# A change to a kernel

A Trainium2 kernel in raw Bass. Each change is traced through the code before it is run; then its result is given, and at the end why.

## The inputs

From the reference program:

~~~python
D_MODEL = 1024
BATCH = 1
SEQ = 512
DEPTH = 2
CHUNK = 64
QBLK = 128
FOX_HEADS = 8
FOX_HEAD_DIM = 64
FOX_WIDTH = FOX_HEADS * FOX_HEAD_DIM
DIFF_HEADS = 4
DIFF_HEAD_DIM = 64
DIFF_V_DIM = 2 * DIFF_HEAD_DIM
DIFF_WIDTH = DIFF_HEADS * DIFF_V_DIM
DIFF_QK_WIDTH = DIFF_HEADS * 2 * DIFF_HEAD_DIM
MIX_WIDTH = FOX_WIDTH + DIFF_WIDTH
IN_COLS = 3 * FOX_WIDTH + FOX_HEADS + 2 * DIFF_QK_WIDTH + DIFF_WIDTH
D_FF = 4 * D_MODEL
N_BUCKETS = 32
MAX_DISTANCE = 128
NORM_EPS = 1e-5
SUBLN_EPS = 1e-5
FORGET_BIAS_INIT = 4.0
kernel_name = "hymba_fox_diffattn_sqrelu_trunk"
_drawn_inputs = setup_inputs
def setup_inputs(seed: int = 0) -> dict:
    key = jax.random.key(seed)
    ks = jax.random.split(key, 16)
    nrm = jax.random.normal
    f32 = jnp.float32
    return {
        "x": nrm(ks[0], (BATCH, SEQ, D_MODEL), f32),
        "w_in": nrm(ks[1], (DEPTH, D_MODEL, IN_COLS), f32) * D_MODEL ** -0.5,
        "b_f": FORGET_BIAS_INIT + 0.1 * nrm(ks[2], (DEPTH, FOX_HEADS), f32),
        "lambda_q1": 0.1 * nrm(ks[3], (DEPTH, DIFF_HEAD_DIM), f32),
        "lambda_k1": 0.1 * nrm(ks[4], (DEPTH, DIFF_HEAD_DIM), f32),
        "lambda_q2": 0.1 * nrm(ks[5], (DEPTH, DIFF_HEAD_DIM), f32),
        "lambda_k2": 0.1 * nrm(ks[6], (DEPTH, DIFF_HEAD_DIM), f32),
        "subln_g": 1.0 + 0.02 * nrm(ks[7], (DEPTH, DIFF_V_DIM), f32),
        "w_out": nrm(ks[8], (DEPTH, MIX_WIDTH, D_MODEL), f32) * MIX_WIDTH ** -0.5,
        "norm_attn_g": 1.0 + 0.02 * nrm(ks[9], (DEPTH, D_MODEL), f32),
        "norm_mlp_g": 1.0 + 0.02 * nrm(ks[10], (DEPTH, D_MODEL), f32),
        "w_mlp_in": nrm(ks[11], (DEPTH, D_MODEL, D_FF), f32) * D_MODEL ** -0.5,
        "w_mlp_out": nrm(ks[12], (DEPTH, D_FF, D_MODEL), f32) * D_FF ** -0.5,
        "rel_bias_table": 0.5 * nrm(ks[13], (N_BUCKETS, DIFF_HEADS), f32),
        "final_norm_g": 1.0 + 0.02 * nrm(ks[14], (D_MODEL,), f32),
    }
def setup_inputs(seed=0):
    import zlib
    import numpy as np
    out = dict(_drawn_inputs(seed))
    spreads = {}
    factors = {'b_f': 57.48, 'subln_g': 4.457, 'final_norm_g': 8.363, 'norm_mlp_g': 4.686}
    for name, (base, spread) in spreads.items():
        noise = np.random.default_rng([zlib.crc32(name.encode()), seed]).standard_normal(out[name].shape)
        drawn = base * np.exp(spread * noise) if base else spread * noise
        out[name] = __import__('jax').numpy.asarray(drawn.astype(out[name].dtype))
    for name, factor in factors.items():
        out[name] = (out[name] * factor).astype(out[name].dtype)
    return out
~~~

## The kernel

This version passes the check below. Parts that the changes do not touch are left out, as marked.

~~~python
import math
from contextlib import ExitStack
import concourse.bass as bass
from concourse import mybir
F32 = mybir.dt.float32
F32R = mybir.dt.float32r
BF16 = mybir.dt.bfloat16
ACT = mybir.ActivationFunctionType
ALU = mybir.AluOpType
P = 128
D = 1024
S = 512
DEPTH = 2
FF = 4 * D
KT = D // P
HK = KT // 2
TT = S // P
HD = 64
FOX_HEADS = 8
DIFF_HEADS = 4
WIDTH = 512
N_BUCKETS = 32
CHUNK = 64
EPS = 1e-5
BIG = 1e30
COLS = 256
PK = 4
RING = 4
BIAS_L = 640
GROUPS = FF // D
GROUP_UNITS = 16
DIFF_V = 8
FOX_IN = 12
OUT_DIFF = 24
OUT_FOX = 32
MLP = 40
UNITS = MLP + GROUPS * GROUP_UNITS
PIECES = 96
GM, GN, SUBG, BF, LINIT, LSUB, LQ, WFF = 0, 8, 16, 17, 18, 19, 20, 20 + 4 * HD
NPAR = WFF + KT * FOX_HEADS
DIFF_STEPS, FOX_STEPS = 16, 32
STEPS = DIFF_STEPS + FOX_STEPS
SUBMAPS = 64
DRAIN = 4
PRS = 4
PRIMED = 4
POOL_PIECES = range(16, 32)
TAKEN = KT
NEWTON_STEPS, GATE_STEPS, LAM_STEPS, SUB_STEPS = 3, 4, 5, 4
def bank_of(u):
    return u % 2 if DIFF_V <= u < OUT_FOX else u % 4
def last_in_bank(u):
    if u < 4 or u >= MLP:
        return u - 4
    return max(i for i in range(u) if bank_of(i) == bank_of(u))
def first_piece(u):
    if u < OUT_DIFF:
        return u // 2 * 2
    if u < MLP:
        return OUT_DIFF + (u - OUT_DIFF) // 2
    return (u - (MLP - 32)) // 2 * 2
def pieces_after(u):
    if u % 2 == 0:
        return []
    n = first_piece(u) + RING
    return [n] if OUT_DIFF <= u < MLP else [n, n + 1]
def splits(layer, n, g=0):
    own = POOL_PIECES.stop - POOL_PIECES.start
    if n in POOL_PIECES:
        return layer * own + n - POOL_PIECES.start + 1
    return layer * (PIECES - own) + GROUP_UNITS * g + n + 1 - (own if n >= POOL_PIECES.stop else 0)
def share(i, turns, chunks):
    return range(i * chunks // turns, (i + 1) * chunks // turns)
def units_ending(i, turns, units, per_unit):
    return [u for n, u in enumerate(units) if (n + 1) * per_unit - 1 in share(i, turns, len(units) * per_unit)]
def submaps_of(s):
    if s < DIFF_STEPS:
        return [(2 * s + i, 2 * (s // 4) + i) for i in range(2)]
    return [(SUBMAPS // 2 + s - DIFF_STEPS, (s - DIFF_STEPS) // 4)]
def finished_tile(s):
    if s < DIFF_STEPS + DRAIN:
        return (s - DRAIN) // 4 if s >= DRAIN and (s - DRAIN) % 4 == 3 else None
    return None
def fox_tile(s):
    s -= DIFF_STEPS + DRAIN
    return DIFF_HEADS + s // 8 if s >= 0 and s % 8 == 7 else None
def has_scores(i, diff, lead):
    return i + lead < DIFF_STEPS + 2 if diff else i + lead < FOX_STEPS
def tile_after(s, diff):
    return finished_tile(s) if diff else fox_tile(s)
def turn_order():
    order = []
    for diff, first, count in ((True, 0, DIFF_STEPS), (False, DIFF_STEPS, FOX_STEPS)):
        for s in range(first, first + count + DRAIN):
            if s < first + count:
                order.append(("step", s))
            if tile_after(s, diff) is not None:
                order.append(("tile", tile_after(s, diff)))
    return order
TURNS = turn_order()
TURN_OF = {t: i for i, t in enumerate(TURNS)}
DIFF_TURNS, FOX_TURNS = DIFF_STEPS + DRAIN, FOX_STEPS + DRAIN
def build(nc, x_d, w_d, par_d, g0_d, gf_d, const_d, tab_d, onehot_d, out_d):
    with ExitStack() as ctx:
        cursor = [(nc.sbuf_base + 31) // 32 * 32]
        def sb(name, shape, dt=F32, at=None):
            size = 2 if dt == BF16 else 4
            for n in shape[1:]:
                size *= n
            place[name] = cursor[0] if at is None else at
            t = nc.alloc_sbuf_tensor_at(name, shape, dt, offset=place[name])
            if at is None:
                cursor[0] += (size + 31) // 32 * 32
            return t
        def sem(name):
            return ctx.enter_context(nc.semaphore(name))
# ... lines 117 to 129 left out
        def tiles_of(*spots):
            return [place[name] + 4 * S * t for name, tiles in spots for t in tiles]
        def act_tiles(*tiles):
            return [(name, [t]) for t in tiles for name in ("act_hi", "act_lo")]
# ... lines 134 to 170 left out
        bank = [ctx.enter_context(nc.psum_tensor(f"bank{i}", [P, S], F32)) for i in range(8)]
        SB, TB, OB = 2, 4, 6
        slip_scratch = nc.dram_tensor("slip_scratch", (DIFF_HEADS, P * BIAS_L), F32).ap()
        bias_scratch = nc.dram_tensor("bias_scratch", (P, DIFF_HEADS * S), F32).ap()
        decay_scratch = nc.dram_tensor("decay_scratch", (1, FOX_HEADS * S), F32).ap()
# ... lines 176 to 191 left out
        unit_taken = sem("unit_taken")
# ... lines 193 to 203 left out
        bias_masked = sem("bias_masked")
        stack_hi, stack_lo = sem("stack_hi"), sem("stack_lo")
        tab_ready, tab_used = sem("tab_ready"), sem("tab_used")
        wff_hi_ready, wff_lo_ready = sem("wff_hi_ready"), sem("wff_lo_ready")
# ... lines 208 to 222 left out
        o_out = sem("o_out")
        o_sq = sem("o_sq")
        sub_step, sub_ln, sub_exp, sub_ready = sem("sub_step"), sem("sub_ln"), sem("sub_exp"), sem("sub_ready")
        mix_hi, mix_lo = sem("mix_hi"), sem("mix_lo")
        fin_ready = sem("fin_ready")
        block = ctx.enter_context(nc.Block())
        def mix_tile(n):
            return HK + n if n < DIFF_HEADS else n - DIFF_HEADS
        def query_tiles(s, m):
            if s < DIFF_STEPS:
                return *stacked["diff"][m], dv, slice(s // 4 * P, s // 4 * P + P)
            return *stacked["fox"][m], fv, slice(m * HD, m * HD + HD)
        def is_stacked(u):
            return u < OUT_DIFF and u % FOX_IN < 8
        def scratch(u):
            return scr[:, u % 2, :] if u < FOX_IN else fv[:, 2 + u % 2, :]
        def stack_parts(u):
            parts, i = [], u % FOX_IN
            for m in (2 * (i % 4), 2 * (i % 4) + 1):
                q, k_hi, k_lo = stacked["diff" if u < FOX_IN else "fox"][m]
                own, other = (slice(0, HD), slice(HD, P))[::1 if m % 2 == 0 else -1]
                if i < 4:
                    parts.append((own, q[own, :], q[own, :], q[other, :]))
                else:
                    parts += [(own, k_hi[own, :], k_hi[rows, :], k_lo[rows, :]) for rows in (own, other)]
            return parts
        def stack_count(layer, u, n):
            i = u % FOX_IN
            return 48 * layer + u // FOX_IN * 24 + (2 * i if i < 4 else 8 + 4 * (i - 4)) + n
        def wait_split(engine, layer, n, g=0):
            if n in POOL_PIECES:
                engine.wait_ge(w_lo_pool, splits(layer, n))
            else:
                engine.wait_ge(w_lo_ready, splits(layer, n, g) + PRIMED)
        @block.sync
        def _(sp):
            def piece(layer, n, slot):
                sp.dma_start(raw[:, slot, :], w_d[bass.ds(layer * PIECES + n, 1), :, :].rearrange("o p c -> (o p) c")
                             ).then_inc(raw_in[slot], 16)
            def some_pieces(layer, a, b):
                for n in range(a, b):
                    wait_split(sp, layer, n - RING)
                    piece(layer, n, n % RING)
            def rings(layer, a, b):
                with sp.Fori(a // RING, b // RING) as ring:
                    for i in range(RING):
                        sp.wait_ge(w_lo_ready, splits(layer, a) + PRIMED + RING * ring + i - RING - a)
                        piece(layer, RING * ring + i, i)
            def head_bias(h):
                sp.dma_start(bias[:, h % 2, :], bias_scratch[:, h * S:(h + 1) * S]).then_inc(bias_in[h % 2], 16)
            with sp.Fori(0, DEPTH) as layer:
# ... lines 274 to 297 left out
                some_pieces(layer, 22, 30)
                sp.wait_ge(unit_done, UNITS * layer + OUT_DIFF)
                for a, b in ((2, 4), (4, FOX_HEADS)):
                    sp.dma_start(decay[:, a - 2:b - 2, :].rearrange("p h s -> p (h s)"),
# ... lines 302 to 310 left out
        def _(pe):
            def products(out, stationary, moving, first, last):
                (s_hi, s_lo), (m_hi, m_lo) = stationary, moving
                nc.tensor.matmul(out, s_hi, m_hi, start=first, stop=False)
                nc.tensor.matmul(out, s_hi, m_lo, start=False, stop=False)
                return nc.tensor.matmul(out, s_lo, m_hi, start=False, stop=last)
            def weights(su, kk, cols):
                slot = (first_piece(su) + kk // PK) % RING
                return w_hi[:, slot, kk % PK, cols], w_lo[:, slot, kk % PK, cols]
            def wait_bank(layer, u, before):
                pe.wait_ge(unit_taken, layer * UNITS + before + 1 + TAKEN)
            def one_k(layer, g, su, kk, act, kts):
                hi, lo = act
                if su % 2 == 0 and kk % PK == 0:
                    wait_split(pe, layer, first_piece(su) + kk // PK, g)
                cols = slice(su % 2 * P, su % 2 * P + P)
                return products(bank[bank_of(su)][:], weights(su, kk, cols), (hi[:, kts[kk], :], lo[:, kts[kk], :]),
                                kk == 0, kk == len(kts) - 1)
            def unit(layer, g, su, act, kts=range(KT), tile_wait=None):
                wait_bank(layer, su, last_in_bank(su) + GROUP_UNITS * g)
                for kk in range(len(kts)):
                    if tile_wait:
                        tile_wait(kk)
                    last = one_k(layer, g, su, kk, act, kts)
                    if kk == len(kts) - 1:
                        last.then_inc(unit_done, 1)
                    yield
            def side_by_side(layer, g, units, act, kts, tile_wait, before_last=None):
                for su in units:
                    wait_bank(layer, su, last_in_bank(su) + GROUP_UNITS * g)
                    for kk in range(len(kts) - 1):
                        if su == units[0]:
                            tile_wait(kk)
                        one_k(layer, g, su, kk, act, kts)
                if before_last:
                    before_last()
                tile_wait(len(kts) - 1)
                for su in units:
                    one_k(layer, g, su, len(kts) - 1, act, kts).then_inc(unit_done, 1)
            def v_unit(layer, u):
                wait_bank(layer, u, last_in_bank(u))
                for i in range(2):
                    tok = slice((2 * (u % 2) + i) * P, (2 * (u % 2) + i + 1) * P)
                    for kk in range(KT):
                        if u % 2 == 0 and i == 0 and kk % PK == 0:
                            wait_split(pe, layer, first_piece(u) + kk // PK)
                        last = products(bank[bank_of(u)][:, i * COLS:(i + 1) * COLS],
                                        (xg_hi[:, kk, tok], xg_lo[:, kk, tok]), weights(u, kk, slice(0, COLS)),
                                        kk == 0, kk == KT - 1)
                        if i == 1 and kk == KT - 1:
                            last.then_inc(unit_done, 1)
                        if kk % 2:
                            yield
            def whole(chunks):
                for _ in chunks:
                    pass
            def sum_of_squares(n_tiles):
                pe.wait_ge(const_in, 16 * 3)
                pe.wait_ge(x_sq, n_tiles)
                nc.tensor.matmul(bank[OB][:], ones[:], sq[:], start=True, stop=True).then_inc(ss_ready, 1)
            def scores(layer, s):
                n = (s % 4 + 1) * P
                if s == DIFF_STEPS:
                    pe.wait_ge(stack_lo, stack_count(layer, FOX_IN + 7, 4))
                for c, m in submaps_of(s):
                    q, k_hi, k_lo, _, _ = query_tiles(s, m)
                    if c >= 2:
                        pe.wait_ge(score_out, SUBMAPS * layer + c - 1)
                    out, fox = bank[SB + c % 2], s >= DIFF_STEPS
                    nc.tensor.matmul(out[:, 0:n], q[:, n - P:n], k_hi[:, 0:n], start=True, stop=False)
                    last = nc.tensor.matmul(out[:, 0:n], q[:, n - P:n], k_lo[:, 0:n], start=False, stop=not fox)
                    if fox:
                        last = nc.tensor.matmul(out[:, n - P:n], ident_b[:], mask_b[:], start=False, stop=True)
                    last.then_inc(score_ready, 1)
            def wait_transpose_bank(layer, t):
                if t >= 2:
                    kind, n = TURNS[t - 2]
                    if kind == "tile":
                        pe.wait_ge(mix_lo, 8 * layer + n + 1)
                    elif n < DIFF_STEPS:
                        pe.wait_ge(pt_diff, DIFF_STEPS * layer + n + 1)
                    else:
                        pe.wait_ge(pt_fox, FOX_STEPS * layer + n - DIFF_STEPS + 1)
            def transpose_probs(layer, s):
                c, t = submaps_of(s)[0][0], TURN_OF["step", s]
                wait_transpose_bank(layer, t)
                if s < DIFF_STEPS:
                    pe.wait_ge(mixed_maps, DIFF_STEPS * layer + s + 1)
                else:
                    pe.wait_ge(exp_ready, SUBMAPS * layer + c + 1)
                for i in range(s % 4 + 1):
                    cols = slice(i * P, (i + 1) * P)
                    last = nc.tensor.transpose(bank[TB + t % 2][:, cols], pr[:, c % PRS, cols], ident[:])
                last.then_inc(turn_ready, 1)
            def values(layer, s):
# ... lines 406 to 412 left out
                if s == DIFF_STEPS:
                    pe.wait_ge(unit_taken, layer * UNITS + OUT_DIFF + TAKEN)
                width = cols.stop - cols.start
                for kt in range(s % 4 + 1):
# ... lines 417 to 419 left out
            def transpose_outputs(layer, n):
                t = TURN_OF["tile", n]
                wait_transpose_bank(layer, t)
                if n < DIFF_HEADS:
                    pe.wait_ge(sub_ready, DIFF_HEADS * layer + n + 1)
                else:
                    pe.wait_ge(o_out, STEPS * layer + DIFF_STEPS + 8 * (n - DIFF_HEADS) + 8)
                for i in range(TT):
                    last = nc.tensor.transpose(bank[TB + t % 2][:, i * P:(i + 1) * P], outq[:, n % 2, i, :], ident[:])
                last.then_inc(turn_ready, 1)
            def attention(layer, first, count, lead, chunks, n_chunks):
                diff, turns = first == 0, count + DRAIN
                for i in range(turns):
                    s = first + i
                    todo = len(share(i, turns, n_chunks))
                    if has_scores(i, diff, lead):
                        scores(layer, s + lead)
# ... lines 437 to 455 left out
            with pe.Fori(0, DEPTH) as layer:
# ... lines 457 to 472 left out
                pe.wait_ge(unit_taken, layer * UNITS + DIFF_V + TAKEN)
                pe.wait_ge(stack_lo, stack_count(layer, 7, 4))
                scores(layer, 0)
                for u in range(DIFF_V + 2, FOX_IN):
                    whole(v_unit(layer, u))
                pe.wait_ge(unit_taken, layer * UNITS + FOX_IN + TAKEN)
                pe.wait_ge(decay_ready, layer + 1)
                def fox_in():
                    for u in range(FOX_IN, FOX_IN + 8):
                        yield from unit(layer, 0, u, xg)
                    for u in range(FOX_IN + 8, OUT_DIFF):
                        yield from v_unit(layer, u)
                attention(layer, 0, DIFF_STEPS, 1, fox_in(), 12 * KT)
                def out_diff():
                    for u in range(OUT_DIFF, OUT_FOX):
                        yield from unit(layer, 0, u, act, range(HK, KT), lambda kk: pe.wait_ge(mix_lo, 8 * layer + kk + 1))
                attention(layer, DIFF_STEPS, FOX_STEPS, 2, out_diff(), 8 * HK)
# ... lines 490 to 492 left out
                for u in range(OUT_FOX + 4, MLP):
                    whole(unit(layer, 0, u, act, range(HK)))
                def mlp_group(g, first):
                    side_by_side(layer, g, (MLP, MLP + 1), xg, range(KT),
                                 lambda kk: pe.wait_ge(unit_taken, layer * UNITS + OUT_FOX + kk + 1 + TAKEN),
                                 (lambda: sum_of_squares(16 * layer + 2 * KT)) if first else None)
                    for u in range(MLP + 2, MLP + 8):
                        whole(unit(layer, g, u, xg))
                    side_by_side(layer, g, (MLP + 8, MLP + 9), act, range(KT), lambda kk: pe.wait_ge(
                        unit_taken, layer * UNITS + MLP + GROUP_UNITS * g + kk + 1 + TAKEN))
                    for u in range(MLP + 10, MLP + 16):
                        whole(unit(layer, g, u, act))
# ... lines 505 to 509 left out
        def _(act):
            def piece(layer, n, g=0):
                slot = n % RING
                act.wait_ge(raw_in[slot], 16 * (layer * (PIECES // RING) + g * (GROUP_UNITS // RING) + n // RING + 1))
                nc.scalar.activation(w_hi[:, slot, :, :].rearrange("p k c -> p (k c)"), raw[:, slot, :], ACT.Copy
                                     ).then_inc(w_hi_ready, 1)
            def pieces(layer, u, g=0, last=False):
                todo = [n for n in pieces_after(u) if n not in POOL_PIECES and not (last and n >= 32 + GROUP_UNITS)]
                if todo:
                    act.wait_ge(unit_done, layer * UNITS + GROUP_UNITS * g + u + 1)
                for n in todo:
                    piece(layer, n, g)
            def scaled_x(m, count, gains):
                act.wait_ge(x_ready, count)
                nc.scalar.activation(xg_hi[:, m, :], x[:, m, :], ACT.Copy, scale=par[:, gains + m:gains + m + 1]).then_inc(x_hi, 1)
            def stack_high(layer, u):
                act.wait_ge(unit_taken, layer * UNITS + u + 1 + TAKEN)
                for own, _, hi, _ in stack_parts(u):
                    nc.scalar.activation(hi, scratch(u)[own, :], ACT.Copy).then_inc(stack_hi, 1)
            def rsqrt_of_sum(n):
                act.wait_ge(ss_ready, n)
                nc.scalar.activation(scr[:, 0, :], bank[OB][:], ACT.Ln, scale=1.0 / D, bias=eps[:]).then_inc(ln_ready, 1)
                act.wait_ge(ln_ready, n)
                nc.scalar.activation(scr[:, 0, :], scr[:, 0, :], ACT.Exp, scale=-0.5).then_inc(rexp_ready, 1)
            def softmax(layer, s):
                for c, _ in submaps_of(s):
                    n = (s % 4 + 1) * P
                    act.wait_ge(score_out, SUBMAPS * layer + c + 1)
                    nc.scalar.activation(pr[:, c % PRS, 0:n], pr[:, c % PRS, 0:n], ACT.Exp, scale=-1.0,
                                         bias=neg_max[:, c % 16:c % 16 + 1], accum_out=sums[:, c % 16:c % 16 + 1]
                                         ).then_inc(exp_ready, 1)
# ... lines 541 to 556 left out
            def mixed_hi(layer, n):
                t = TURN_OF["tile", n]
                act.wait_ge(turn_ready, len(TURNS) * layer + t + 1)
                src, dst = bank[TB + t % 2][:], act_hi[:, mix_tile(n), :]
                if n < DIFF_HEADS:
                    nc.scalar.activation(dst, src, ACT.Copy, scale=subg[:]).then_inc(mix_hi, 1)
                else:
                    nc.scalar.activation(dst, src, ACT.Copy).then_inc(mix_hi, 1)
            def sublayer_rsqrt(layer, n):
                act.wait_ge(sub_step, SUB_STEPS * (DIFF_HEADS * layer + n) + 1)
                nc.scalar.activation(rv[:, 1, :], rv[:, 0, :], ACT.Ln).then_inc(sub_ln, 1)
                act.wait_ge(sub_ln, DIFF_HEADS * layer + n + 1)
                nc.scalar.activation(rv[:, 1, :], rv[:, 1, :], ACT.Exp, scale=-0.5).then_inc(sub_exp, 1)
            def attention(layer, first, count, lead, units, per_unit):
                diff, turns = first == 0, count + DRAIN
                for i in range(turns):
                    s = first + i
                    if has_scores(i, diff, lead):
                        softmax(layer, s + lead)
                    if i < count and diff:
                        t, n = TURN_OF["step", s], (s % 4 + 1) * P
                        act.wait_ge(turn_ready, len(TURNS) * layer + t + 1)
                        if s >= 2:
                            act.wait_ge(pv_ready, STEPS * layer + s - 1)
                        nc.scalar.activation(pt[:, s % 2, 0:n], bank[TB + t % 2][:, 0:n], ACT.Copy).then_inc(pt_diff, 1)
                    if 0 < i <= count:
                        outputs(layer, s - 1)
                    if diff and i >= 5 and i % 4 == 1:
                        sublayer_rsqrt(layer, (i - 5) // 4)
                    if tile_after(s, diff) is not None:
                        mixed_hi(layer, tile_after(s, diff))
                    for u in units_ending(i, turns, units, per_unit):
                        if is_stacked(u):
                            stack_high(layer, u)
                        pieces(layer, u)
            nc.scalar.preload_act_table_set("natural_log_exp_and_others")
            act.dma_start(dk[0:N_BUCKETS, 2, :], tab_d).then_inc(tab_in, 16)
            act.dma_start(dk[0:N_BUCKETS, 0:2, :].rearrange("p a b -> p (a b)")[:, 0:BIAS_L], onehot_d).then_inc(tab_in, 16)
            act.dma_start(par[:, GN:GN + KT], g0_d).then_inc(g0_in, 16)
            for i in range(4):
                act.dma_start(x[:, 2 * i:2 * i + 2, :], x_d[:, 2 * i:2 * i + 2, :]).then_inc(x_in[i], 16)
            act.dma_start(ones[:], const_d[2]).then_inc(const_in, 16)
            act.dma_start(ident[:], const_d[0]).then_inc(const_in, 16)
            act.dma_start(dk[:, 3, 0:P], const_d[1]).then_inc(const_in, 16)
            act.dma_start(gf[:], gf_d).then_inc(gf_in, 16)
            act.wait_ge(g0_in, 16)
# ... lines 603 to 613 left out
            with act.Fori(0, DEPTH) as layer:
                piece(layer, 0)
                piece(layer, 1)
                scaled_x(KT - 1, 16 * layer + KT, GN)
                piece(layer, 2)
                piece(layer, 3)
                rsqrt_of_sum(2 * layer + 1)
                act.wait_ge(par_in, 16 * layer + 16)
                nc.scalar.activation(wff_hi[:], par[:, WFF:NPAR].rearrange("p (k c) -> p k c", c=FOX_HEADS), ACT.Copy
                                     ).then_inc(wff_hi_ready, 1)
                act.wait_ge(lam_step, LAM_STEPS * layer + 2)
                nc.scalar.activation(lam[:, 0:2], lam[:, 0:2], ACT.Exp).then_inc(lam_exp, 1)
                for u in range(0, 8):
                    stack_high(layer, u)
                    pieces(layer, u)
                act.wait_ge(gate_step, GATE_STEPS * layer + 3)
                nc.scalar.activation(scr[0:8, 1, :], scr[0:8, 1, :], ACT.Exp).then_inc(gate_exp, 1)
                act.wait_ge(gate_exp, layer + 1)
                nc.scalar.activation(scr[0:8, 1, :], scr[0:8, 1, :], ACT.Ln, bias=1.0).then_inc(gate_ln, 1)
                for u in range(DIFF_V, DIFF_V + 2):
                    pieces(layer, u)
                softmax(layer, 0)
                for u in range(DIFF_V + 2, FOX_IN):
                    pieces(layer, u)
                attention(layer, 0, DIFF_STEPS, 1, range(FOX_IN, OUT_DIFF), KT)
                attention(layer, DIFF_STEPS, FOX_STEPS, 2, range(OUT_DIFF, OUT_FOX), HK)
                for m in range(KT):
                    scaled_x(m, 16 * layer + KT + m + 1, GM)
                    pieces(layer, OUT_FOX + m)
                def mlp_group(g, first, last):
                    for i in range(8):
                        if first and i == 0:
                            rsqrt_of_sum(2 * layer + 2)
                        act.wait_ge(t_ready, 32 * layer + 8 * g + i + 1)
                        nc.scalar.activation(act_hi[:, i, :], scr[:, i % 2, :], ACT.Square).then_inc(hid_hi, 1)
                        pieces(layer, MLP + i, g, last)
                    for i in range(8, 16):
                        if last and i < 15:
                            scaled_x(i - 8, 16 * layer + 2 * KT + i - 8 + 1, GN)
                        pieces(layer, MLP + i, g, last)
                mlp_group(0, True, False)
                with act.Fori(1, GROUPS - 1) as g:
# ... lines 656 to 659 left out
        def _(dve):
            V = nc.vector
            def piece(layer, n, g=0):
                slot = n % RING
                dve.wait_ge(w_hi_ready, splits(layer, n, g))
                V.tensor_tensor(w_lo[:, slot, :, :].rearrange("p k c -> p (k c)"), raw[:, slot, :],
                                w_hi[:, slot, :, :].rearrange("p k c -> p (k c)").bitcast(F32), ALU.subtract
                                ).then_inc(w_lo_ready, 1)
            def pieces(layer, u, g=0, last=False):
                for n in pieces_after(u):
                    if n not in POOL_PIECES and not (last and n >= 32 + GROUP_UNITS):
                        piece(layer, n, g)
            def x_low(m, count, gains):
                dve.wait_ge(x_hi, count)
                V.scalar_tensor_tensor(xg_lo[:, m, :], x[:, m, :], par[:, gains + m:gains + m + 1], xg_hi[:, m, :].bitcast(F32),
                                       ALU.mult, ALU.subtract).then_inc(unit_taken, 1)
            def norm_factor(n):
                dve.wait_ge(ss_ready, n)
                dve.wait_ge(rexp_ready, n)
                r0, t = scr[:, 0, :], scr[:, 1, :]
                V.tensor_scalar(t, bank[OB][:], 1.0 / D, EPS, ALU.mult, ALU.add).then_inc(newton, 1)
                dve.wait_ge(newton, NEWTON_STEPS * (n - 1) + 1)
                V.tensor_tensor(t, t, r0, ALU.mult).then_inc(newton, 1)
                dve.wait_ge(newton, NEWTON_STEPS * (n - 1) + 2)
                V.scalar_tensor_tensor(t, t, -0.5, r0, ALU.mult, ALU.mult).then_inc(newton, 1)
                dve.wait_ge(newton, NEWTON_STEPS * n)
                V.scalar_tensor_tensor(r[:], t, 1.5, r0, ALU.add, ALU.mult).then_inc(r_ready, 1)
                dve.wait_ge(r_ready, n)
            def left(layer, u):
                dve.wait_ge(unit_done, layer * UNITS + u + 1)
            def take_input(layer, u):
                left(layer, u)
                ps, i = bank[bank_of(u)], u % FOX_IN
                if i < 8:
                    last = V.scalar_tensor_tensor(scratch(u), ps[:], -(HD ** -0.5) if i < 4 else 1.0, r[:], ALU.mult, ALU.mult)
                else:
                    v, c0 = dv if u < FOX_IN else fv, (i - 8) // 2 * COLS
                    for half in range(2):
                        tt = 2 * (u % 2) + half
                        last = V.tensor_scalar(v[:, tt, c0:c0 + COLS], ps[:, half * COLS:(half + 1) * COLS],
                                               rcol[:, tt:tt + 1], None, ALU.mult)
                last.then_inc(unit_taken, 1)
            def stack_low(layer, u):
                parts = stack_parts(u)
                dve.wait_ge(stack_hi, stack_count(layer, u, len(parts)))
                for own, hi, _, lo in parts:
                    V.tensor_tensor(lo, scratch(u)[own, :], hi.bitcast(F32), ALU.subtract).then_inc(stack_lo, 1)
            def take_output(layer, u):
                left(layer, u)
                m = (u - OUT_DIFF) % 8
                add = V.tensor_tensor(x[:, m, :], bank[bank_of(u)][:], x[:, m, :], ALU.add)
                if u < OUT_FOX:
                    add.then_inc(unit_taken, 1)
                else:
                    add.then_inc(x_ready, 1)
                    x_low(m, 16 * layer + KT + m + 1, GM)
            def softmax_in(layer, s):
                n, fox = (s % 4 + 1) * P, s >= DIFF_STEPS
                head = (s - DIFF_STEPS) // 4 if fox else s // 4
                for c, _ in submaps_of(s):
                    if not fox and s % 4 == 0:
                        dve.wait_ge(bias_in[head % 2], 32 * layer + 16 * (head // 2) + 16)
                    if fox and head in (0, 2, 4) and s % 4 == 0:
                        dve.wait_ge(decay_rest[head // 4] if head else decay_in, 16 * layer + 16)
                    dve.wait_ge(score_ready, SUBMAPS * layer + c + 1)
                    if s >= PRS // 2:
                        owner = max(s - PRS, (s + DIFF_STEPS - PRS) // 2) if fox else s - PRS // 2
                        dve.wait_ge(turn_ready, len(TURNS) * layer + TURN_OF["step", owner] + 1)
                    dve.sem_inc(score_seen, 1)
                    if fox:
                        add = scr[:, head, 0:n] if head < 2 else decay[:, head - 2, 0:n]
                    else:
                        add = bias[:, head % 2, S - n:S]
                    V.tensor_tensor_reduce(out=pr[:, c % PRS, 0:n], in0=bank[SB + c % 2][:, 0:n], in1=add, scale=1.0,
                                           scalar=3e38, op0=ALU.add, op1=ALU.min, accum_out=neg_max[:, c % 16:c % 16 + 1]
                                           ).then_inc(score_out, 1)
            def reciprocals(layer, s):
                c, n = submaps_of(s)[0][0], len(submaps_of(s))
                dve.wait_ge(exp_ready, SUBMAPS * layer + c + n)
                V.reciprocal(rsum[:, c % 16:c % 16 + n], sums[:, c % 16:c % 16 + n]).then_inc(rsum_ready, 1)
            def combine(layer, s):
                c, n = submaps_of(s)[0][0], (s % 4 + 1) * P
                dve.wait_ge(rsum_ready, STEPS * layer + s + 1)
                V.tensor_scalar(wgt[:, s % 4:s % 4 + 1], sums[:, c % 16:c % 16 + 1], rsum[:, c % 16 + 1:c % 16 + 2], nlam[:],
                                ALU.mult, ALU.mult).then_inc(wgt_ready, 1)
                dve.wait_ge(wgt_ready, DIFF_STEPS * layer + s + 1)
                first, second = pr[:, c % PRS, 0:n], pr[:, c % PRS + 1, 0:n]
                V.scalar_tensor_tensor(first, second, wgt[:, s % 4:s % 4 + 1], first, ALU.mult, ALU.add).then_inc(mixed_maps, 1)
            def mixed_low(layer, n):
                dve.wait_ge(mix_hi, 8 * layer + n + 1)
                src, kt = bank[TB + TURN_OF["tile", n] % 2][:], mix_tile(n)
                hi = act_hi[:, kt, :].bitcast(F32)
                if n < DIFF_HEADS:
                    V.scalar_tensor_tensor(act_lo[:, kt, :], src, subg[:], hi, ALU.mult, ALU.subtract).then_inc(mix_lo, 1)
                else:
                    V.tensor_tensor(act_lo[:, kt, :], src, hi, ALU.subtract).then_inc(mix_lo, 1)
            def sublayer_mean(layer, n):
                dve.wait_ge(o_sq, DIFF_STEPS * layer + 4 * (n + 1))
                V.tensor_scalar(rv[:, 0, :], ssq[:, n % 2, :], 1.0 / P, EPS, ALU.mult, ALU.add).then_inc(sub_step, 1)
            def sublayer_norm(layer, n):
                base = SUB_STEPS * (DIFF_HEADS * layer + n)
                dve.wait_ge(sub_exp, DIFF_HEADS * layer + n + 1)
                V.tensor_tensor(rv[:, 2, :], rv[:, 0, :], rv[:, 1, :], ALU.mult).then_inc(sub_step, 1)
                dve.wait_ge(sub_step, base + 2)
                V.scalar_tensor_tensor(rv[:, 2, :], rv[:, 2, :], -0.5, rv[:, 1, :], ALU.mult, ALU.mult).then_inc(sub_step, 1)
                dve.wait_ge(sub_step, base + 3)
                V.scalar_tensor_tensor(rv[:, 3, :], rv[:, 2, :], 1.5, rv[:, 1, :], ALU.add, ALU.mult).then_inc(sub_step, 1)
                dve.wait_ge(sub_step, base + 4)
                o = outq[:, n % 2, :, :]
                V.tensor_tensor(o, o, rv[:, 3, :].unsqueeze(2).broadcast_to((P, TT, P)), ALU.mult).then_inc(sub_ready, 1)
            def attention(layer, first, count, lead, units, per_unit, take):
                diff, turns = first == 0, count + DRAIN
                for i in range(turns):
                    s = first + i
                    if i < count and diff:
                        reciprocals(layer, s)
                        combine(layer, s)
                    if has_scores(i, diff, lead):
                        softmax_in(layer, s + lead)
                    if i < count and not diff:
                        reciprocals(layer, s)
                        t, n = TURN_OF["step", s], (s % 4 + 1) * P
                        dve.wait_ge(turn_ready, len(TURNS) * layer + t + 1)
                        dve.wait_ge(pv_ready, STEPS * layer + s - 1)
                        V.tensor_copy(pt[:, s % 2, 0:n], bank[TB + t % 2][:, 0:n]).then_inc(pt_fox, 1)
                    if diff and i >= 5 and i % 4 == 1:
                        sublayer_mean(layer, (i - 5) // 4)
                    if diff and i >= 6 and i % 4 == 2:
                        sublayer_norm(layer, (i - 6) // 4)
                    if tile_after(s, diff) is not None:
                        mixed_low(layer, tile_after(s, diff))
                    for u in units_ending(i - 1, turns, units, per_unit):
                        if is_stacked(u):
                            stack_low(layer, u)
                    for u in units_ending(i, turns, units, per_unit):
                        take(layer, u)
                        pieces(layer, u)
            V.memset(eps[:], EPS).then_inc(w_lo_ready, PRIMED)
            V.memset(dk[N_BUCKETS:2 * N_BUCKETS, 0:3, :], 0.0).then_inc(tab_padded, 1)
            V.memset(lam[:], 0.0).then_inc(setup, 1)
            dve.wait_ge(g0_in, 16)
            for i in range(5):
                if i < 4:
                    dve.wait_ge(x_in[i], 16)
                    V.memset(rcol[:, i:i + 1], 0.0).then_inc(x_ready, 2)
                if i > 0:
# ... lines 806 to 808 left out
            with dve.Fori(0, DEPTH) as layer:
# ... lines 810 to 818 left out
                for i in range(2):
                    a = LQ + 2 * i * HD
                    V.tensor_tensor_reduce(out=pr[:, 0, 0:HD], in0=par[:, a:a + HD], in1=par[:, a + HD:a + 2 * HD], scale=1.0,
                                           scalar=0.0, op0=ALU.mult, op1=ALU.add, accum_out=lam[:, i:i + 1]
                                           ).then_inc(lam_step, 1)
                    dve.wait_ge(lam_step, LAM_STEPS * layer + i + 1)
                dve.wait_ge(lam_exp, layer + 1)
                V.tensor_tensor(lam[:, 2:3], lam[:, 1:2], lam[:, 0:1], ALU.subtract).then_inc(lam_step, 1)
                dve.wait_ge(lam_step, LAM_STEPS * layer + 3)
                V.tensor_tensor(nlam[:], lam[:, 2:3], par[:, LINIT:LINIT + 1], ALU.subtract).then_inc(lam_step, 1)
                V.tensor_tensor(subg[:], par[:, SUBG:SUBG + 1], par[:, LSUB:LSUB + 1], ALU.mult).then_inc(lam_step, 1)
                dve.wait_ge(lam_step, LAM_STEPS * (layer + 1))
                for u in range(0, 8):
                    take_input(layer, u)
                    stack_low(layer, u)
                    pieces(layer, u)
                y, e = scr[0:8, 0, :], scr[0:8, 1, :]
                dve.wait_ge(gate_ready, layer + 1)
                V.tensor_tensor(y, bank[OB][0:8, :], r[0:8, :], ALU.mult).then_inc(gate_step, 1)
                dve.wait_ge(gate_step, GATE_STEPS * layer + 1)
                V.tensor_scalar(y, y, par[0:FOX_HEADS, BF:BF + 1], None, ALU.add).then_inc(gate_step, 1)
                dve.wait_ge(gate_step, GATE_STEPS * layer + 2)
                V.scalar_tensor_tensor(e, y, -1.0, y, ALU.mult, ALU.min).then_inc(gate_step, 1)
                V.tensor_scalar(low, y, 0.0, None, ALU.min).then_inc(gate_step, 1)
                dve.wait_ge(rt_ready, layer + 1)
                V.tensor_copy(rcol[:], bank[OB + 1][:].rearrange("p (t c) -> p t c", c=P)[:, :, 0]).then_inc(rcol_ready, 1)
                dve.wait_ge(rcol_ready, layer + 1)
                dve.wait_ge(gate_step, GATE_STEPS * (layer + 1))
                dve.wait_ge(gate_ln, layer + 1)
                V.tensor_tensor_scan(scr[0:8, 0, :], low, e, 0.0, ALU.add, ALU.subtract).then_inc(decay_ready, 1)
                dve.wait_ge(bias_saved, 16)
                for u in range(DIFF_V, DIFF_V + 2):
                    take_input(layer, u)
                    pieces(layer, u)
                softmax_in(layer, 0)
                for u in range(DIFF_V + 2, FOX_IN):
                    take_input(layer, u)
                    pieces(layer, u)
                attention(layer, 0, DIFF_STEPS, 1, range(FOX_IN, OUT_DIFF), KT, take_input)
                attention(layer, DIFF_STEPS, FOX_STEPS, 2, range(OUT_DIFF, OUT_FOX), HK, take_output)
                for u in range(OUT_FOX, MLP):
                    take_output(layer, u)
                    pieces(layer, u)
                def mlp_group(g, first, last):
                    u0 = MLP + GROUP_UNITS * g
                    for i in range(8):
                        if first and i == 0:
                            norm_factor(2 * layer + 2)
                        left(layer, u0 + i)
# ... lines 868 to 871 left out
                        V.tensor_tensor(act_lo[:, i, :], pt[:, i % 2, :], act_hi[:, i, :].bitcast(F32), ALU.subtract
                                        ).then_inc(unit_taken, 1)
                        pieces(layer, MLP + i, g, last)
                    for i in range(8, 16):
                        m = i - 8
# ... lines 877 to 882 left out
                        else:
                            add.then_inc(unit_taken, 1)
                        pieces(layer, MLP + i, g, last)
                mlp_group(0, True, False)
                with dve.Fori(1, GROUPS - 1) as g:
# ... lines 888 to 894 left out
        def _(pool):
            G = nc.gpsimd
            def square_x(m, norm, first=False):
                count = KT * norm + m + 1
                pool.wait_ge(x_ready, count)
                if m == 0:
                    if not first:
                        pool.wait_ge(ss_ready, norm)
                    G.tensor_tensor(sq, x[:, m, :], x[:, m, :], ALU.mult).then_inc(x_sq, 1)
                else:
                    pool.wait_ge(x_sq, count - 1)
                    G.tensor_tensor(pt[:, 1, :], x[:, m, :], x[:, m, :], ALU.mult).then_inc(acc_step, 1)
                    pool.wait_ge(acc_step, (KT - 1) * norm + m)
                    G.tensor_tensor(sq, sq, pt[:, 1, :], ALU.add).then_inc(x_sq, 1)
            def piece(layer, u, n):
                slot = n % RING
                hi, lo, src = w_hi[:, slot, :, :], w_lo[:, slot, :, :], raw[:, slot, :]
                pool.wait_ge(raw_in[slot], 16 * (layer * (PIECES // RING) + n // RING + 1))
                pool.wait_ge(unit_done, layer * UNITS + u + 1)
                G.tensor_tensor(hi.rearrange("p k c -> p (k c)"), src, ones[:, 0:1].broadcast_to((P, PK * COLS)), ALU.mult
                                ).then_inc(w_hi_pool, 1)
                pool.wait_ge(w_hi_pool, splits(layer, n))
                G.tensor_tensor(lo.rearrange("p k c -> p (k c)"), src, hi.rearrange("p k c -> p (k c)").bitcast(F32),
                                ALU.subtract).then_inc(w_lo_pool, 1)
            G.memset(dk[2 * N_BUCKETS:P, 0:3, :], 0.0).then_inc(tab_padded, 1)
# ... lines 920 to 946 left out
                def mlp_group(g, last):
                    for i in range(8):
                        pool.wait_ge(t_ready, 32 * layer + 8 * g + i + 1)
                        G.tensor_tensor(pt[:, i % 2, :], scr[:, i % 2, :], scr[:, i % 2, :], ALU.mult).then_inc(hid_sq, 1)
                    if last:
                        for m in range(KT):
                            square_x(m, 2 * layer + 2)
# ... lines 954 to 956 left out
def t5_one_hot():
    import numpy as np
    rel = np.arange(-(S - 1), BIAS_L - S + 1)
    half, exact, n = N_BUCKETS // 2, N_BUCKETS // 4, np.abs(rel)
    far = np.log(np.maximum(n, 1).astype(np.float32) / np.float32(exact)) / np.float32(math.log(128 / exact))
    far = np.minimum(exact + (far * np.float32(half - exact)).astype(np.int32), half - 1)
    bucket = np.where(rel > 0, half, 0) + np.where(n < exact, n, far)
    return (bucket[None, :] == np.arange(N_BUCKETS)[:, None]).astype(np.float32)
def kernel(x, w_in, b_f, lambda_q1, lambda_k1, lambda_q2, lambda_k2, subln_g, w_out, norm_attn_g, norm_mlp_g,
# ... lines 966 to 969 left out
    def blocks(w):
        w = np.asarray(w).reshape(-1, PK, P, w.shape[1] // COLS, COLS)
        return w.transpose(3, 0, 2, 1, 4).reshape(-1, P, PK * COLS)
    def rows(g):
        return np.asarray(g).reshape(KT, P).T
# ... lines 975 to 1007 left out
    args = [nc.dram_tensor("in_" + n, a.shape, F32, kind="ExternalInput").ap() for n, a in arrays.items()]
    out = nc.dram_tensor("out_T", (P, KT, S), F32, kind="ExternalOutput").ap()
# ... lines 1010 to 1013 left out
~~~

## The check

Each version is built for the chip and then run in the instruction-level simulator with its race detector on. The run must end, and the outputs must be finite and agree with the reference within bounds. A version can fail by a data race, a semaphore race, a deadlock, NaN or inf, wrong values, a read of memory that it has not written, or a refusal by the build. The simulator fills memory that was never written with NaN and refuses most reads of bytes that still belong to an earlier tile.

## Change 1, to the kernel above

~~~diff
--- before.py
+++ after.py
@@ -73,6 +73,11 @@
     return range(i * chunks // turns, (i + 1) * chunks // turns)
 def units_ending(i, turns, units, per_unit):
     return [u for n, u in enumerate(units) if (n + 1) * per_unit - 1 in share(i, turns, len(units) * per_unit)]
+def is_stacked(u):
+    return u < OUT_DIFF and u % FOX_IN < 8
+def stack_turn(i, turns, units, per_unit):
+    now, before = (units_ending(j, turns, units, per_unit) for j in (i, i - 1))
+    return [(u, 2, 4) for u in before if is_stacked(u) and u % FOX_IN >= 4] + [(u, 0, 2) for u in now if is_stacked(u)]
 def submaps_of(s):
     if s < DIFF_STEPS:
         return [(2 * s + i, 2 * (s // 4) + i) for i in range(2)]
@@ -232,8 +237,6 @@
             if s < DIFF_STEPS:
                 return *stacked["diff"][m], dv, slice(s // 4 * P, s // 4 * P + P)
             return *stacked["fox"][m], fv, slice(m * HD, m * HD + HD)
-        def is_stacked(u):
-            return u < OUT_DIFF and u % FOX_IN < 8
         def scratch(u):
             return scr[:, u % 2, :] if u < FOX_IN else fv[:, 2 + u % 2, :]
         def stack_parts(u):
@@ -370,8 +373,8 @@
                 nc.tensor.matmul(bank[OB][:], ones[:], sq[:], start=True, stop=True).then_inc(ss_ready, 1)
             def scores(layer, s):
                 n = (s % 4 + 1) * P
-                if s == DIFF_STEPS:
-                    pe.wait_ge(stack_lo, stack_count(layer, FOX_IN + 7, 4))
+                if s >= DIFF_STEPS and (s - DIFF_STEPS) % 8 == 0:
+                    pe.wait_ge(stack_lo, stack_count(layer, FOX_IN + 4 + (s - DIFF_STEPS) // 8, 4))
                 for c, m in submaps_of(s):
                     q, k_hi, k_lo, _, _ = query_tiles(s, m)
                     if c >= 2:
@@ -522,9 +525,9 @@
             def scaled_x(m, count, gains):
                 act.wait_ge(x_ready, count)
                 nc.scalar.activation(xg_hi[:, m, :], x[:, m, :], ACT.Copy, scale=par[:, gains + m:gains + m + 1]).then_inc(x_hi, 1)
-            def stack_high(layer, u):
+            def stack_high(layer, u, first, end):
                 act.wait_ge(unit_taken, layer * UNITS + u + 1 + TAKEN)
-                for own, _, hi, _ in stack_parts(u):
+                for own, _, hi, _ in stack_parts(u)[first:end]:
                     nc.scalar.activation(hi, scratch(u)[own, :], ACT.Copy).then_inc(stack_hi, 1)
             def rsqrt_of_sum(n):
                 act.wait_ge(ss_ready, n)
@@ -585,9 +588,9 @@
                         sublayer_rsqrt(layer, (i - 5) // 4)
                     if tile_after(s, diff) is not None:
                         mixed_hi(layer, tile_after(s, diff))
+                    for u, a, b in stack_turn(i, turns, units, per_unit):
+                        stack_high(layer, u, a, b)
                     for u in units_ending(i, turns, units, per_unit):
-                        if is_stacked(u):
-                            stack_high(layer, u)
                         pieces(layer, u)
             nc.scalar.preload_act_table_set("natural_log_exp_and_others")
             act.dma_start(dk[0:N_BUCKETS, 2, :], tab_d).then_inc(tab_in, 16)
@@ -623,9 +626,10 @@
                                      ).then_inc(wff_hi_ready, 1)
                 act.wait_ge(lam_step, LAM_STEPS * layer + 2)
                 nc.scalar.activation(lam[:, 0:2], lam[:, 0:2], ACT.Exp).then_inc(lam_exp, 1)
-                for u in range(0, 8):
-                    stack_high(layer, u)
-                    pieces(layer, u)
+                for u in range(0, 8, 2):
+                    pieces(layer, u + 1)
+                    stack_high(layer, u, 0, 4)
+                    stack_high(layer, u + 1, 0, 4)
                 act.wait_ge(gate_step, GATE_STEPS * layer + 3)
                 nc.scalar.activation(scr[0:8, 1, :], scr[0:8, 1, :], ACT.Exp).then_inc(gate_exp, 1)
                 act.wait_ge(gate_exp, layer + 1)
@@ -691,6 +695,8 @@
                 left(layer, u)
                 ps, i = bank[bank_of(u)], u % FOX_IN
                 if i < 8:
+                    if i >= 2:
+                        dve.wait_ge(stack_lo, stack_count(layer, u - 2, 2 if i < 6 else 4))
                     last = V.scalar_tensor_tensor(scratch(u), ps[:], -(HD ** -0.5) if i < 4 else 1.0, r[:], ALU.mult, ALU.mult)
                 else:
                     v, c0 = dv if u < FOX_IN else fv, (i - 8) // 2 * COLS
@@ -699,9 +705,9 @@
                         last = V.tensor_scalar(v[:, tt, c0:c0 + COLS], ps[:, half * COLS:(half + 1) * COLS],
                                                rcol[:, tt:tt + 1], None, ALU.mult)
                 last.then_inc(unit_taken, 1)
-            def stack_low(layer, u):
-                parts = stack_parts(u)
-                dve.wait_ge(stack_hi, stack_count(layer, u, len(parts)))
+            def stack_low(layer, u, first, end):
+                parts = stack_parts(u)[first:end]
+                dve.wait_ge(stack_hi, stack_count(layer, u, first + len(parts)))
                 for own, hi, _, lo in parts:
                     V.tensor_tensor(lo, scratch(u)[own, :], hi.bitcast(F32), ALU.subtract).then_inc(stack_lo, 1)
             def take_output(layer, u):
@@ -776,6 +782,8 @@
                         combine(layer, s)
                     if has_scores(i, diff, lead):
                         softmax_in(layer, s + lead)
+                    for u, a, b in stack_turn(i - 1, turns, units, per_unit):
+                        stack_low(layer, u, a, b)
                     if i < count and not diff:
                         reciprocals(layer, s)
                         t, n = TURN_OF["step", s], (s % 4 + 1) * P
@@ -788,9 +796,6 @@
                         sublayer_norm(layer, (i - 6) // 4)
                     if tile_after(s, diff) is not None:
                         mixed_low(layer, tile_after(s, diff))
-                    for u in units_ending(i - 1, turns, units, per_unit):
-                        if is_stacked(u):
-                            stack_low(layer, u)
                     for u in units_ending(i, turns, units, per_unit):
                         take(layer, u)
                         pieces(layer, u)
@@ -828,12 +833,15 @@
                 V.tensor_tensor(nlam[:], lam[:, 2:3], par[:, LINIT:LINIT + 1], ALU.subtract).then_inc(lam_step, 1)
                 V.tensor_tensor(subg[:], par[:, SUBG:SUBG + 1], par[:, LSUB:LSUB + 1], ALU.mult).then_inc(lam_step, 1)
                 dve.wait_ge(lam_step, LAM_STEPS * (layer + 1))
-                for u in range(0, 8):
+                for u in range(0, 8, 2):
                     take_input(layer, u)
-                    stack_low(layer, u)
-                    pieces(layer, u)
+                    take_input(layer, u + 1)
+                    pieces(layer, u + 1)
+                    stack_low(layer, u, 0, 4)
+                    stack_low(layer, u + 1, 0, 4)
                 y, e = scr[0:8, 0, :], scr[0:8, 1, :]
                 dve.wait_ge(gate_ready, layer + 1)
+                dve.wait_ge(stack_lo, stack_count(layer, 7, 4))
                 V.tensor_tensor(y, bank[OB][0:8, :], r[0:8, :], ALU.mult).then_inc(gate_step, 1)
                 dve.wait_ge(gate_step, GATE_STEPS * layer + 1)
                 V.tensor_scalar(y, y, par[0:FOX_HEADS, BF:BF + 1], None, ALU.add).then_inc(gate_step, 1)
~~~

### Trace

1. The hunks in order.
 - `is_stacked` moves to module level, and `stack_turn` is new: it splits a stacked unit's parts over two turns.
 - The nested `is_stacked` is removed.
 - PE `scores` waits on `stack_lo` at s = 16, 24, 32, 40 instead of only at 16.
 - ACT `stack_high` gets a part range, and attention calls it from `stack_turn(i)`. The opening loop goes by pairs, with `pieces(u + 1)` first.
 - DVE `take_input` gets a `stack_lo` wait before writing `scratch(u)`. `stack_low` gets a range. In attention it moves up behind `softmax_in`.
 - DVE opening loop: take, take, pieces, low, low. A `stack_lo` wait precedes the gate's write of `y`.

2. Names and totals. `stack_turn` uses `OUT_DIFF`, `FOX_IN`, `share` and `units_ending`, all module level and defined above. The only caller left, `stack_turn`, finds the global `is_stacked`. `stack_count` gives 2 for i < 4 and 4 for i in 4..7: 8 + 16 = 24 per half, 48 per layer. `[0:4]` of a two-part list gives 2, so units 0..3 still post 2 and the constants agree.

3. Fox unit turns. There are 96 chunks over 20 turns, `share(i)` = 96i//20 .. 96(i+1)//20. Last chunks 7, 15, 23, 31, 39, 47, 55, 63 fall in turns 1, 3, 4, 6, 8, 9, 11, 13 for units 12..19. Units 20 to 23 end at 14, 16, 18, 19.

4. Are all parts issued once, in count order, on ACT? Units 12..15 issue (0,2) at turns 1, 3, 4, 6. Then turn 8: 16(0,2); 9: 16(2,4), 17(0,2); 10: 17(2,4); 11: 18(0,2); 12: 18(2,4); 13: 19(0,2); 14: 19(2,4). At turn 9 the "before" list precedes "now", so the order stays monotone. DVE plays the same list one turn later, through turn 15, below the 20 turns. At i = 0, `share(-1)` is range(-5, 0) and contains no unit end, nor does `share(-2)`. In the fox phase the units are 24..31, and `is_stacked` is false.

5. Does a half wait cover what `stack_low` reads? For i >= 4 the parts are (m even, rows own), (m even, other), (m odd, own), (m odd, other). The low parts read `k_hi[own, :]` of their own m, written by that pair's first part. For 16(0,2) the wait is 24 + 8 + 2 = 34, after both parts of m even. For 16(2,4), `first + len(parts)` = 4, so 36. The split falls exactly between heads, and all `stack_hi` increments come from ACT.

6. Scratch reuse, opening loop. Unit 2 writes `scr[:, 0]` after `stack_count(0, 2)` = 2. Unit 6 waits for unit 4's four: 8 + 4 = 12. Unit 7 waits for 16. Each low had waited for ACT's highs, so ACT's reads of that slot are finished too. `take_input(1)` now precedes unit 0's stacking, but slot 1 was last used by `norm_factor`, which ends with `dve.wait_ge(r_ready, n)`. `y` and `e` follow `stack_count(7, 4)` = 24, the half's total.

7. Scratch reuse, attention. Unit 14 (turn 4) needs 26, posted at turn 2. Unit 15 (turn 6) needs unit 13, lowered at turn 4. Unit 16 (turn 8) needs 14, lowered at 5. Unit 17 (turn 9, i = 5) needs 15, lowered at 7. Unit 18 (turn 11) needs 24 + 8 + 4 = 36, posted at turn 10. Unit 19 (turn 13) needs 40, posted at 11. Every self-wait looks back in DVE's program order. The `2 if i < 6 else 4` choice matches the kind of unit u - 2.

8. Does a v unit overwrite live scratch? Units 20 and 22 write `fv` tiles 0 and 1, while scratch is tiles 2 and 3. Unit 21 writes tiles 2 and 3 at turn 16. Unit 19's last low issues at turn 15 on the same DVE queue, after waiting for all ACT reads. The remaining write-after-read is DVE against DVE; the Trainium skill describes the Vector queue as strict FIFO and says that a next op that is held does not start until the pipe empties. The stale case it warns of is read-after-write, which is not this one. The scratch writes themselves had been observed through `unit_taken` and `stack_hi`.

9. Does PE read heads before they are stacked? `has_scores` with lead 1 is true to i = 16, so scores 16 is issued at turn 15 and 17 at turn 16. Head = (s - 16) // 4: s 16..23 use heads 0, 1, made by K unit 16, and the wait is 36. At s = 24, 32, 40 the waits are 40, 44, 48, covering units 17, 18, 19. The count is cumulative, so the q units 12..15 are included. If scores 16 still needed all 48 it would hang, since DVE's turn 15 `softmax_in(16)` precedes low 19(2,4). With 36, posted at turn 10, it does not.

10. Opening-loop deadlock? ACT `pieces(1)` waits `unit_done` for unit 1, then makes pieces 4 and 5. DVE takes 0 and 1 before its `pieces(1)`, so PE's unit 4 finds bank 0 released. ACT `pieces(5)` needs units 4 and 5: their weights are pieces 4 and 5, made in trip 0, and their banks were released in trip 0. `pieces` of an even unit is empty, so removing those calls loses nothing. In trip 3, takes 6 and 7 wait, besides `unit_done`, only on lows from trip 2, and `pieces(7)` makes 10 and 11.

11. Attention deadlock from the earlier `stack_low`? At DVE turn i it needs ACT turn i - 1. ACT `sublayer_rsqrt(n)` is at turn 4n+5 and needs `sublayer_mean(n)` at DVE turn 4n+5. `mixed_hi(n)` at 4n+7 needs `sublayer_norm(n)` at DVE 4n+6. `softmax` needs `score_out` of the same turn, and `stack_high` a take of an earlier or the same turn. So ACT turn i - 1 never needs DVE turn i on the printed lines. Bank release: unit 18 starts at chunk 48, turn 10, and needs 16 taken at turn 8; unit 21 starts at turn 15 and needs 19 taken at turn 13.

12. Left out: parts of `attention` on PE, `outputs`, `values`, and the placement of the stacked tiles. The diff changes none of them. Fox stack writes now run up to turn 14 on ACT and 15 on DVE, still inside the diff phase.

13. Operands keep their partition ranges: low reads `scratch(u)[own]` and `hi[own]`, both starting in one quadrant. No new memory or shape appears.

14. Weighing. No fault follows from the printed lines. The riskiest new access is PE's read of fox K tiles for s = 16..23, which begins while unit 19 is still being stacked; the wait at `stack_count(layer, FOX_IN + 4 + (s - DIFF_STEPS) // 8, 4)` closes it. Some risk stays in unseen placements. The forecast is a pass.

Verdict before the run: it passes the check (chance of passing: 90 in 100).

### Result

The version failed with a data race.

~~~text
RaceCondition: Single-core race (core 0)
WRITE(fv_59) without proper synchronization with prior op READ(fv_59) which is DVE instruction #254, but this WRITE is only synchronized with DVE instructions through #252.
Prior Instruction I-6200 : DVE TensorTensor out=[dt.float32r@fox7_2_108_set:[[512, 64], [1, 512]]] in=[dt.float32@fv_59_set+132608:[[2048, 64], [1, 512]], dt.float32@fox7_1_107_set+32768:[[512, 64], [1, 512]]] op=AluOpType.subtract  update:S[stack_lo]++1
Current Instruction I-6215 : DVE TensorScalarPtr out=[dt.float32@fv_59_set+1536:[[2048, 128], [1, 256]]] in=[dt.float32@bank1_set+256:[[512, 128], [1, 256]], dt.float32@rcol_125_set+3:[[4, 128], [1, 1]]] op0=AluOpType.mult reverse0=False op1=AluOpType.bypass reverse1=False apply_transpose=False is_tensor_scalar_addr=False is_scalar_tensor_tensor=False is_tensor_tensor_scan=False negate_second_output=False  update:S[unit_taken]++1
~~~

## Trying a fix

I-6200 is DVE's last low part of unit 19: it reads `fv[64:128, 3, :]` and writes the `other` rows of head 7's `k_lo`, posting `stack_lo`. I-6215 is the second half of `take_input` for unit 21: bank 1, `tt` = 3, `c0` = 0, so it overwrites columns 0 to 255 of that tile. Change 1 splits unit 19, and `stack_turn(i - 1)` moves its second pair to DVE turn 15, behind `softmax_in(layer, 16)`; unit 21 is taken at turn 16. No wait in between covers #254, only DVE work through #252; queue order is not accepted. The new `stack_lo` wait sits only under `i < 8`. A repair must observe unit 19's four lows before unit 21 writes. Placing it in the v branch keeps the split; unit 23 follows it, and units 20 and 22 write tiles 0 and 1.

~~~diff
--- before.py
+++ after.py
@@ -700,4 +700,6 @@
                     last = V.scalar_tensor_tensor(scratch(u), ps[:], -(HD ** -0.5) if i < 4 else 1.0, r[:], ALU.mult, ALU.mult)
                 else:
+                    if u == FOX_IN + 9:
+                        dve.wait_ge(stack_lo, stack_count(layer, FOX_IN + 7, 4))
                     v, c0 = dv if u < FOX_IN else fv, (i - 8) // 2 * COLS
                     for half in range(2):
~~~

The awaited count is 48 * layer + 24 + 8 + 12 + 4 = 48 * (layer + 1), exactly the total that unit 19's last low posts. All those increments come from DVE at turn 15 or before, and unit 21 is taken at turn 16, so the wait cannot hang. Unit 18's reads of tile 2 are covered by the same count. The remaining risk is another overlap hidden in a left-out placement, since fox lows now run later. A pass is expected. Chance of passing: 87 in 100.

The patched version passed the check.

The run confirms that the added wait ends the report and that 48 * (layer + 1) is reached without a hang; it was not run on a chip. The patch cures the fault for the check and keeps the change's split. What it gives up is small: half 0 of unit 21 also waits for unit 19's lows, though tile 2 needs only unit 18's. No other printed place needs the wait.

## Why change 1 failed

The rule is the race detector's: a DVE overwrite of bytes that an earlier DVE instruction read needs an observed increment or an explicit drain. In the passing kernel the take had no direct wait either. Unit 19's lows ran in turn 14, PE's `scores(16)` waited for the full `stack_lo` count, and DVE's turn-15 `score_ready` wait carried that order back. The change cuts PE's wait to 36 in layer 0 and issues unit 19's last two lows only after DVE's turn-15 `score_ready` wait; DVE's turn-16 wait rests on PE's `scores(17)`, which does not wait for `stack_lo`. On a chip, the Trainium skill calls the Vector queue strict FIFO and measures staleness for read-after-write; this is write-after-read.

On a chip. Only the checker objects to this; by the code and the pages no harm to the result on a chip follows (not run).

The trace in hindsight. Step 8 found the exact pair, unit 19's last low in turn 15 and unit 21's write in turn 16, then closed it with "strict FIFO" and "The stale case it warns of is read-after-write, which is not this one." That argues about the chip; the check is the race detector. The printed code hinted at the stricter rule: the same change adds `dve.wait_ge(stack_lo, ...)` in the `i < 8` branch, for scratch reuse on the same engine, and leaves the `else` branch bare. The patched version fills that gap.

Step 9 set the wait at 36 where the kernel had 48 and asked only about PE's reads and a hang. It did not ask what DVE had learned through `score_ready`. Step 14 therefore named the PE read of K tiles as the riskiest access, when it was the `fv` write.

The turn numbers in steps 3, 4 and 7 hold, and so does the claim in step 9 that 48 would hang.

To carry over. When a wait on one engine is weakened or its producer moved later, list the overwrites on the producer's own engine that were ordered only through that wait and its return signal. Under this race detector, a DVE overwrite of bytes that an earlier DVE instruction read needs an explicit drain of that engine in between or an observed increment, from the reader or from a later compute instruction of its engine, directly or by way of another engine, even on a FIFO queue.
